# A change to a kernel

A Trainium2 kernel in Tile for eight cores. Each change is traced through the code before it is run; then its result is given, and at the end why.

## The reference

~~~python
import jax, jax.numpy as jnp
from jax import lax
import numpy as np
D_MODEL = 2048
BATCH = 1
SEQ = 512
DEPTH = 1
CONV_WIDTH = D_MODEL // 2
CONV_K = 3
HEAD_DIM = 128
ATTN_WIDTH = D_MODEL // 2
N_HEADS = ATTN_WIDTH // HEAD_DIM
D_FF = 4 * D_MODEL
BLOCK_Q = 128
EPS = 1e-6
SPLIT_SIZES = (CONV_WIDTH, CONV_WIDTH, CONV_WIDTH,
               ATTN_WIDTH, ATTN_WIDTH, ATTN_WIDTH,
               N_HEADS, D_MODEL, D_MODEL)
IN_COLS = sum(SPLIT_SIZES)
SPLIT_POINTS = tuple(int(v) for v in np.cumsum(SPLIT_SIZES)[:-1])
kernel_name = "hybrid_conv_fox_gated_block"
def rmsnorm(x, g):
    xf = x.astype(jnp.float32)
    y = xf * lax.rsqrt(jnp.mean(xf * xf, axis=-1, keepdims=True) + EPS)
    return (y * g.astype(jnp.float32)).astype(x.dtype)
def causal_dwconv(u, w):
    s = u.shape[1]
    up = jnp.pad(u, ((0, 0), (CONV_K - 1, 0), (0, 0)))
    y = w[0] * up[:, 0:s, :]
    for j in range(1, CONV_K):
        y = y + w[j] * up[:, j:j + s, :]
    return y
def forgetting_attention(q, k, v, log_f):
    b, s, h, d = q.shape
    nb = s // BLOCK_Q
    c = jnp.cumsum(log_f, axis=1).transpose(0, 2, 1)
    qh = q.transpose(0, 2, 1, 3)
    kh = k.transpose(0, 2, 1, 3)
    vh = v.transpose(0, 2, 1, 3)
    scale = float(d) ** -0.5
    q_blocks = qh.reshape(b, h, nb, BLOCK_Q, d).transpose(2, 0, 1, 3, 4)
    c_blocks = c.reshape(b, h, nb, BLOCK_Q).transpose(2, 0, 1, 3)
    k_pos = jnp.arange(s)
    def one_block(args):
        qb, cb, i = args
        logits = jnp.einsum('bhqd,bhkd->bhqk', qb, kh).astype(jnp.float32) * scale
        logits = logits + cb[..., :, None] - c[..., None, :]
        q_pos = i * BLOCK_Q + jnp.arange(BLOCK_Q)
        causal = k_pos[None, :] <= q_pos[:, None]
        logits = jnp.where(causal, logits, -jnp.inf)
        p = jax.nn.softmax(logits, axis=-1)
        return jnp.einsum('bhqk,bhkd->bhqd', p.astype(vh.dtype), vh)
    out = lax.map(one_block, (q_blocks, c_blocks, jnp.arange(nb)))
    return out.transpose(1, 0, 3, 2, 4).reshape(b, s, h * d)
def setup_float32(seed: int = 0) -> dict:
    key = jax.random.key(0)
    ks = jax.random.split(key, 14)
    nrm = jax.random.normal
    x = nrm(ks[0], (BATCH, SEQ, D_MODEL), jnp.float32)
    g_mix = 1.0 + 0.02 * nrm(ks[1], (DEPTH, D_MODEL), jnp.float32)
    w_in = nrm(ks[2], (DEPTH, D_MODEL, IN_COLS), jnp.float32) * D_MODEL ** -0.5
    b_f = 2.0 + 0.5 * nrm(ks[3], (DEPTH, N_HEADS), jnp.float32)
    b_gate = 0.02 * nrm(ks[4], (DEPTH, 2 * D_MODEL), jnp.float32)
    conv_w = nrm(ks[5], (DEPTH, CONV_K, CONV_WIDTH), jnp.float32) * CONV_K ** -0.5
    w_conv_out = nrm(ks[6], (DEPTH, CONV_WIDTH, D_MODEL), jnp.float32) * CONV_WIDTH ** -0.5
    w_attn_out = nrm(ks[7], (DEPTH, ATTN_WIDTH, D_MODEL), jnp.float32) * ATTN_WIDTH ** -0.5
    w_mix_out = nrm(ks[8], (DEPTH, D_MODEL, D_MODEL), jnp.float32) * D_MODEL ** -0.5
    g_mlp = 1.0 + 0.02 * nrm(ks[9], (DEPTH, D_MODEL), jnp.float32)
    w_ff1 = nrm(ks[10], (DEPTH, D_MODEL, D_FF), jnp.float32) * D_MODEL ** -0.5
    w_ff2 = nrm(ks[11], (DEPTH, D_FF, D_MODEL), jnp.float32) * D_FF ** -0.5
    g_final = 1.0 + 0.02 * nrm(ks[12], (D_MODEL,), jnp.float32)
    return {"x": x, "g_mix": g_mix, "w_in": w_in, "b_f": b_f, "b_gate": b_gate,
            "conv_w": conv_w, "w_conv_out": w_conv_out, "w_attn_out": w_attn_out,
            "w_mix_out": w_mix_out, "g_mlp": g_mlp, "w_ff1": w_ff1, "w_ff2": w_ff2,
            "g_final": g_final}
def reference_float32(x, g_mix, w_in, b_f, b_gate, conv_w, w_conv_out, w_attn_out,
              w_mix_out, g_mlp, w_ff1, w_ff2, g_final):
    b, s, _ = x.shape
    for l in range(DEPTH):
        h = rmsnorm(x, g_mix[l])
        z = jnp.einsum('bsd,dc->bsc', h, w_in[l])
        cb, cc, cv, q, k, v, f_logit, gate_c, gate_a = jnp.split(z, SPLIT_POINTS, axis=-1)
        conv_y = cb * causal_dwconv(cc * cv, conv_w[l])
        conv_branch = jnp.einsum('bsc,cd->bsd', conv_y, w_conv_out[l])
        log_f = jax.nn.log_sigmoid(f_logit.astype(jnp.float32) + b_f[l].astype(jnp.float32))
        attn = forgetting_attention(q.reshape(b, s, N_HEADS, HEAD_DIM),
                                    k.reshape(b, s, N_HEADS, HEAD_DIM),
                                    v.reshape(b, s, N_HEADS, HEAD_DIM), log_f)
        attn_branch = jnp.einsum('bsc,cd->bsd', attn, w_attn_out[l])
        gc = jax.nn.sigmoid(gate_c + b_gate[l, :D_MODEL])
        ga = jax.nn.sigmoid(gate_a + b_gate[l, D_MODEL:])
        merged = gc * conv_branch + ga * attn_branch
        x = x + jnp.einsum('bsd,de->bse', merged, w_mix_out[l])
        h = rmsnorm(x, g_mlp[l])
        u = jnp.square(jax.nn.relu(jnp.einsum('bsd,df->bsf', h, w_ff1[l])))
        x = x + jnp.einsum('bsf,fd->bsd', u, w_ff2[l])
    return rmsnorm(x, g_final)
_drawn_inputs = setup_float32
def setup_float32(seed=0):
    import zlib
    import numpy as np
    out = dict(_drawn_inputs(seed))
    spreads = {}
    factors = {'g_mix': 2.867, 'b_gate': 8.0, 'g_mlp': 11.716, 'g_final': 8.474}
    for name, (base, spread) in spreads.items():
        noise = np.random.default_rng([zlib.crc32(name.encode()), seed]).standard_normal(out[name].shape)
        drawn = base * np.exp(spread * noise) if base else spread * noise
        out[name] = __import__('jax').numpy.asarray(drawn.astype(out[name].dtype))
    for name, factor in factors.items():
        out[name] = (out[name] * factor).astype(out[name].dtype)
    return out
def setup_inputs():
    return {k: jnp.asarray(v).astype(jnp.bfloat16) for k, v in setup_float32(0).items()}
def reference(**inputs):
    out = reference_float32(**{k: v.astype(jnp.float32) for k, v in inputs.items()})
    return jax.tree.map(lambda v: v.astype(jnp.bfloat16), out)
~~~

## The kernel

This version passes the check below. Lines that stand in the diff are not repeated here, as marked.

~~~python
from contextlib import ExitStack
import concourse.bass as bass
from concourse import mybir
BF = mybir.dt.bfloat16
F32 = mybir.dt.float32
ACT = mybir.ActivationFunctionType
ALU = mybir.AluOpType
ET = mybir.EngineType
AX = mybir.AxisListType
C8 = ("core_a", "core_b", "hbm")
GROUPS = [list(range(8))]
D, S, KT = 2048, 512, 16
EPS = 1e-6
NEG = -1e30
NLE = "natural_log_exp_and_others"
SYNC = mybir.DependencyInfo(mybir.DependencyClass.Sync, mybir.DependencyReason.DATA)
def input_shard_spec():
    return {
        "x": (None, C8, None),
        "b_f": (None, C8),
        "conv_w": (None, None, C8),
        "w_conv_out": (None, None, C8),
        "w_attn_out": (None, None, C8),
# ... lines 24 to 30 stand in the diff
    out = outs[0]
    x = ins["x"][0]
    w_in = ins["w_in"][0].rearrange("(k p) c -> p k c", p=128)
    with (
        tc.sbuf_pool(name="const", bufs=1) as cp,
        tc.sbuf_pool(name="wts", bufs=1) as wp,
        tc.sbuf_pool(name="act", bufs=1) as ap,
        tc.sbuf_pool(name="tmp", bufs=3) as tp,
        tc.psum_pool(name="mm", bufs=1) as mmp,
        tc.psum_pool(name="att", bufs=4) as atp,
        tc.manual_schedule(engines={ET.PE, ET.Activation, ET.DVE, ET.SP}),
    ):
        banks = [mmp.tile([128, 512], F32, name=f"bank{i}") for i in range(4)]
        turn = iter(range(10**6))
        def bank():
            return banks[next(turn) % 4]
        def after(dma, ins):
            tc.add_manual_dep(dma.ins, ins.ins.name, SYNC, reason="load paced by compute")
        head = ap.tile([128, 4, 1024], BF, name="head", tag="gm0")
        xs = head[:, 0]
        vrow = cp.tile([16, 128], BF, name="vrow")
        vrow2 = cp.tile([9, 128], BF, name="vrow2")
        nc.sync.dma_start(out=xs, in_=x.rearrange("t (h c) -> (t h) c", h=2))
        nc.sync.dma_start(out=vrow[:], in_=ins["g_mix"][0].rearrange("(k p) -> k p", p=128))
        apid = nc.scalar.partition_id()
        pid = nc.sync.partition_id()
        def load_in(name, off, width, n):
            t = wp.tile([128, KT, width], BF, name=name, tag="w8" if n == 256 else "w4", bufs=2 if n == 256 else 6)
            loads.append(nc.sync.dma_start(out=t[:, :, 0:n], in_=w_in[:, :, bass.ds(pid * n + off, n)]))
            return t
        loads = []
        wgc = wp.tile([128, KT, 256], BF, name="wgc", tag="w8", bufs=2)
        for k in (0, 8):
            nc.scalar.dma_start(out=wgc[:, k:k + 4, :], in_=w_in[:, k:k + 4, bass.ds(apid * 256 + 6152, 256)])
        nc.scalar.preload_act_table_set(NLE)
        nc.sync.dma_start(out=wgc[:, 4:8, :], in_=w_in[:, 4:8, bass.ds(pid * 256 + 6152, 256)])
        bf_c = cp.tile([128, 1], BF, name="bf_c")
        gfin = cp.tile([128, 256], BF, name="gfin")
        xw = ap.tile([128, 2 * D], BF, name="xw", tag="gm1")[0:64, 0:D]
        idb = cp.tile([128, 128], BF, name="idb")
        nc.gpsimd.memset(idb[:], 0.0)
        nc.gpsimd.affine_select(out=idb[:], in_=idb[:], compare_op=ALU.not_equal, fill=1.0, base=0,
                                pattern=[[-1, 128]], channel_multiplier=1)
        idf = cp.tile([128, 128], F32, name="idf")
        onef = cp.tile([128, 128], F32, name="onef")
        upf = cp.tile([128, 128], F32, name="upf")
        maskb = cp.tile([128, 128], BF, name="maskb")
        bones = cp.tile([128, 128], F32, name="bones")
        pairs = cp.tile([128, 128], F32, name="pairs")
        zb = cp.tile([128, 512], BF, name="zb")
        epsc = cp.tile([128, 1], F32, name="epsc")
        nc.vector.memset(zb[:], 0.0)
        red2 = cp.tile([128, 64], F32, name="red2")
        nc.vector.tensor_reduce(out=red2[:], in_=idb[:].rearrange("p (t h) -> p t h", h=2), axis=AX.X, op=ALU.add)
        nc.vector.tensor_copy(pairs[:].rearrange("p (t h) -> p t h", h=2),
                              red2[:].unsqueeze(2).to_broadcast([128, 64, 2]))
        nc.vector.memset(epsc[:], EPS)
        nc.gpsimd.tensor_copy(idf[:], idb[:])
        nc.gpsimd.memset(onef[:], 1.0)
        nc.gpsimd.affine_select(out=upf[:], in_=onef[:], compare_op=ALU.is_ge, fill=0.0, base=0,
                                pattern=[[1, 128]], channel_multiplier=-1)
        nc.gpsimd.affine_select(out=maskb[:], in_=zb[:, 0:128], compare_op=ALU.is_ge, fill=NEG, base=0,
                                pattern=[[-1, 128]], channel_multiplier=1)
        def open_group(dsts):
            group = ExitStack()
            cc = group.enter_context(tc.collective(replica_groups=GROUPS, shared_outs=dsts, sems=len(dsts)))
            return group, cc, iter(cc.sems)
        def gather(grp, dst, src, pattern="R p f -> S p R f", **kw):
            _, cc, sems = grp
            s = next(sems)
            inc = cc.remote_dma_broadcast_einops(dst, src, remote_sem=s, repeat=pattern, **kw)
            cc.wait_inc(s, inc, acquire=[dst])
        def alltoall(grp, dst, src, pattern, sizes):
            _, cc, sems = grp
            s = next(sems)
            inc = cc.remote_dma_broadcast_einops(dst, src, remote_sem=s, rearrange=pattern, sizes=sizes)
            cc.wait_inc(s, inc, acquire=[dst])
        hT = ap.tile([128, 4, 8, 4, 64], BF, name="hT", tag="hx")
        KS = [[h * 8 + 2 * q + j for h in range(2) for j in range(2)] for q in range(4)]
        r1b = ap.tile([128, S], F32, name="r1b")
        r1s = ap.tile([128, S], F32, name="r1s")
        xo = ap.tile([64, 8, 256], BF, name="xo")
        g0 = open_group([hT[:, 0], hT[:, 1], hT[:, 2], hT[:, 3], r1b[:], xo[:]])
        def rstd(o, ss, n):
            t = tp.tile([128, n], F32, name="lnv", tag="lnv")
            nc.scalar.activation(out=t[:], in_=ss, func=ACT.Ln, bias=epsc[:], scale=1.0 / D)
            nc.scalar.activation(out=o, in_=t[:], func=ACT.Exp, scale=-0.5)
        vecs = cp.tile([128, 16], F32, name="vecs")
        ss1 = cp.tile([128, 1], F32, name="ss1")
        r1 = cp.tile([128, 1], F32, name="r1")
        def keep_busy(n, w=512):
            warm = bank()
            for _ in range(n):
                nc.tensor.matmul(warm[:, 0:w], lhsT=zb[:, 0:128], rhs=zb[:, 0:w], start=True, stop=True)
        keep_busy(5)
        vps = atp.tile([128, 16], BF, name="vps", tag="att")
        nc.tensor.transpose(vps[:], vrow[:], idb[0:16, 0:16])
        nc.vector.tensor_copy(vecs[:], vps[:])
        nc.scalar.activation(out=head[:, 1], in_=xs, func=ACT.Square, accum_out=ss1[:])
        evac = []
        for q in range(4):
            ps = atp.tile([128, 2, 128], BF, name="ps", tag="att")
            for j in range(2):
                nc.tensor.transpose(ps[:, j, :], xs[:, (2 * q + j) * 128:(2 * q + j + 1) * 128], idb[:])
            own = head[:, 2, q * 256:(q + 1) * 256].rearrange("p (j t) -> p j t", j=4)
            evac.append(nc.vector.tensor_tensor(
                out=own.rearrange("p (h j) t -> p h j t", h=2), in0=ps[:].rearrange("p j (t h) -> p h j t", h=2),
                in1=vecs[:].rearrange("p (h j) -> p h j", h=2)[:, :, 2 * q:2 * q + 2].unsqueeze(3).to_broadcast([128, 2, 2, 64]),
                op=ALU.mult))
            gather(g0, hT[:, q], own, "R p j t -> S p R j t")
            keep_busy(1, 256)
        rps = atp.tile([128, 1], F32, name="rps", tag="att")
        nc.tensor.matmul(rps[:], lhsT=pairs[:], rhs=ss1[:], start=True, stop=True)
        keep_busy(2)
        rstd(r1[:], rps[:], 1)
        dgr = cp.tile([128, 64], F32, name="dgr")
        nc.vector.tensor_scalar(out=dgr[:], in0=idf[:].rearrange("p (t h) -> p t h", h=2)[:, :, 0], scalar1=r1[:],
                                scalar2=None, op0=ALU.mult)
        rrow = atp.tile([128, 64], F32, name="rrow", tag="att")
        nc.tensor.matmul(rrow[:], lhsT=onef[:], rhs=dgr[:], start=True, stop=True)
        rown = cp.tile([128, 64], F32, name="rown")
        rsent = nc.scalar.copy(out=rown[:], in_=rrow[:])
        gather(g0, r1b[:].rearrange("p (r t) -> p r t", r=8), rown[:], "R p t -> S p R t")
        after(nc.sync.dma_start(out=wgc[:, 12:16, :], in_=w_in[:, 12:16, bass.ds(pid * 256 + 6152, 256)]), evac[0])
        wq = load_in("wq", 3072, 128, 128)
        after(loads[0], evac[3])
        for h in range(2):
            nc.sync.dma_start(
                out=vrow2[5 + 2 * h:7 + 2 * h, :],
                in_=ins["b_gate"][0][bass.ds(pid * 256 + h * D, 256)].rearrange("(m p) -> m p", p=128))
        nc.sync.dma_start(out=vrow2[0:2, :], in_=ins["g_mlp"][0].rearrange("(k p) -> k p", p=128))
        nc.sync.dma_start(out=vrow2[2:5, :], in_=ins["conv_w"][0])
        with nc.allow_non_contiguous_dma(reason="small"):
            nc.sync.dma_start(out=bf_c[:], in_=ins["b_f"][:, :].to_broadcast([128, 1]))
        wk = load_in("wk", 4096, 128, 128)
        after(loads[1], rsent)
        wv = load_in("wv", 5120, 130, 128)
        with nc.allow_non_contiguous_dma(reason="one column"):
            nc.sync.dma_start(out=wv[:, :, 128:129], in_=w_in[:, :, bass.ds(pid + 6144, 1)])
        nc.sync.dma_start(out=xw, in_=x)
        wcc = load_in("wcc", 1024, 128, 128)
# ... lines 172 to 200 stand in the diff
        def bcast_rows(dst, col):
            ps = atp.tile([128, 512], F32, name="bc", tag="att")
            for j in range(4):
                dg = tp.tile([128, 128], F32, name="dg", tag="dg", bufs=2)
                nc.vector.tensor_scalar(out=dg[:], in0=idf[:], scalar1=col[:, j:j + 1], scalar2=None, op0=ALU.mult)
                nc.tensor.matmul(ps[:, j * 128:(j + 1) * 128], lhsT=onef[:], rhs=dg[:], start=True, stop=True)
            nc.vector.tensor_copy(dst, ps[:])
        def proj(w, lo, t0=0, n=512, hook=(-1, None)):
            ps = bank()
            for k in range(KT):
                if k == hook[0]:
                    hook[1]()
                q, j = k // 4, k % 4
                last = nc.tensor.matmul(ps[:, 0:n], lhsT=w[:, KS[q][j], lo:lo + 128],
                                        rhs=hT[:, q, t0 // 64:(t0 + n) // 64, j, :], start=(k == 0), stop=(k == KT - 1))
            return ps, last
        gates = ap.tile([128, 4, S], F32, name="gates", tag="gu")
        def gate_out(ps, g, t0, n):
            t = tp.tile([128, S], F32, name="gt", tag="gt", bufs=2)
            nc.vector.tensor_tensor(out=t[:, 0:n], in0=ps[:, 0:n], in1=r1b[:, t0:t0 + n], op=ALU.mult)
            nc.scalar.activation(out=gates[:, g, t0:t0 + n], in_=t[:, 0:n], func=ACT.Sigmoid, bias=bgf[:, g:g + 1])
        hs = [ap.tile([128, 2, 4, S], BF, name=f"hs{i}", tag="t8", bufs=2) for i in range(2)]
        early = [bank() for m in range(2)]
        for q in range(4):
            for m in range(2):
                for j in range(4):
                    nc.tensor.matmul(early[m][:], lhsT=wgc[:, KS[q][j], m * 128:(m + 1) * 128], rhs=hT[:, q, :, j, :],
                                     start=(q + j == 0), stop=(q + j == 6))
            nc.vector.tensor_copy(hs[q // 2][:, q % 2].rearrange("p j (r t) -> p r j t", r=8), hT[:, q])
        qT = ap.tile([128, S], BF, name="qT")
        kT = ap.tile([128, S], BF, name="kT")
        ps, _ = proj(wq, 0)
        v2 = atp.tile([128, 9], BF, name="v2", tag="att")
        nc.tensor.transpose(v2[:], vrow2[:], idb[0:9, 0:9])
        nc.vector.tensor_copy(vec2[:], v2[:])
        nc.vector.tensor_copy(bff[:], bf_c[:])
        for m in range(2):
            gate_out(early[m], m, 0, 512)
        nc.scalar.preload_act_table_set(NLE)
        nc.vector.tensor_tensor(out=qT[:], in0=ps[:], in1=r1b[:], op=ALU.mult)
        nc.vector.tensor_tensor(out=r1s[:], in0=r1b[:], in1=r1b[:], op=ALU.mult)
        ps, _ = proj(wk, 0)
        nc.vector.tensor_tensor(out=kT[:], in0=ps[:], in1=r1b[:], op=ALU.mult)
        r1c = cp.tile([128, 4], F32, name="r1c")
        rcp = atp.tile([128, 4], F32, name="rcp", tag="att")
        for b in range(4):
            nc.tensor.matmul(rcp[:, b:b + 1], lhsT=r1b[:, b * 128:(b + 1) * 128], rhs=idf[:, 0:1], start=True, stop=True)
        nc.vector.tensor_copy(r1c[:], rcp[:])
        v = ap.tile([128, 4, 128], BF, name="v")
        fl = cp.tile([128, 4], F32, name="fl")
        for b in range(4):
            ps = bank()
            for k in range(KT):
                q, j = k // 4, k % 4
                nc.tensor.matmul(ps[:, 0:129], lhsT=hs[q // 2][:, q % 2, j, b * 128:(b + 1) * 128], rhs=wv[:, KS[q][j], 0:129],
                                 start=(k == 0), stop=(k == KT - 1))
            nc.vector.tensor_scalar(out=fl[:, b:b + 1], in0=ps[:, 128:129], scalar1=r1c[:, b:b + 1], scalar2=bff[:],
                                    op0=ALU.mult, op1=ALU.add)
            nc.vector.tensor_scalar(out=v[:, b, :], in0=ps[:, 0:128], scalar1=r1c[:, b:b + 1], scalar2=None, op0=ALU.mult)
        ga_all = [ap.tile([128, 8, 512], BF, name=f"ga_all{h}", tag=f"gm{h}") for h in range(2)]
        mg_all = [ap.tile([128, 8, 512], BF, name=f"mg_all{h}", tag="t8", bufs=2) for h in range(2)]
        mg = [ap.tile([128, 512], BF, name=f"mg{h}") for h in range(2)]
        h2 = [ap.tile([128, 512], BF, name=f"h2{h}") for h in range(2)]
        x2t = ap.tile([128, 4, 256], BF, name="x2t")
        x2r = ap.tile([128, 4, 256], BF, name="x2r")
        g1 = open_group([ga_all[0][:], ga_all[1][:]])
        nabs = cp.tile([128, 4], F32, name="nabs")
        nc.vector.scalar_tensor_tensor(out=nabs[:], in0=fl[:], scalar=-1.0, in1=fl[:], op0=ALU.mult, op1=ALU.min)
        ef = cp.tile([128, 4], F32, name="ef")
        nc.scalar.activation(out=ef[:], in_=nabs[:], func=ACT.Exp)
        lf = cp.tile([128, 4], F32, name="lf")
        nc.scalar.activation(out=lf[:], in_=ef[:], func=ACT.Ln, bias=1.0)
        logf = cp.tile([128, 4], F32, name="logf")
        nc.vector.scalar_tensor_tensor(out=logf[:], in0=fl[:], scalar=0.0, in1=lf[:], op0=ALU.min, op1=ALU.subtract)
        pref = cp.tile([128, 4], F32, name="pref")
        nc.vector.memset(pref[:, 0:1], 0.0)
        for j in range(1, 4):
            nc.vector.tensor_tensor(out=pref[:, j:j + 1], in0=pref[:, j - 1:j], in1=logf[:, j - 1:j], op=ALU.add)
        ca = [ap.tile([128, 2, 256], BF, name=f"ca{h}") for h in range(2)]
        ncb = ap.tile([128, S], F32, name="ncb")
        scale = float(128) ** -0.5
        def scores(bs):
            mid = []
            for b in bs:
                w = 128 * (b + 1)
                sp = atp.tile([128, 512], F32, name="sp", tag="att")
                nc.tensor.matmul(sp[:, 0:w], lhsT=qT[:, b * 128:(b + 1) * 128], rhs=kT[:, 0:w], start=True, stop=False)
                nc.tensor.matmul(sp[:, b * 128:w], lhsT=idb[:], rhs=maskb[:], start=False, stop=True)
                lg = tp.tile([128, 512], F32, name="lg", tag="lg", bufs=2)
                nc.vector.scalar_tensor_tensor(out=lg[:, 0:w], in0=sp[:, 0:w], scalar=scale, in1=ncb[:, 0:w],
                                               op0=ALU.mult, op1=ALU.add)
                nmx = tp.tile([128, 1], F32, name="nmx", tag="nmx")
                nc.vector.tensor_reduce(out=nmx[:], in_=lg[:, 0:w], axis=AX.X, op=ALU.max, negate=True)
                pe = tp.tile([128, 512], F32, name="pe", tag="pe", bufs=2)
                sm = tp.tile([128, 1], F32, name="sm", tag="sm")
                nc.scalar.activation(out=pe[:, 0:w], in_=lg[:, 0:w], func=ACT.Exp, bias=nmx[:], accum_out=sm[:])
                mid.append((w, pe, sm))
            out = []
            for w, pe, sm in mid:
                rs = tp.tile([128, 1], F32, name="rs", tag="rs")
                nc.vector.reciprocal(out=rs[:], in_=sm[:])
                pb = tp.tile([128, 512], BF, name="pb", tag="pb", bufs=2)
                nc.vector.tensor_scalar(out=pb[:, 0:w], in0=pe[:, 0:w], scalar1=rs[:], scalar2=None, op0=ALU.mult)
                out.append(pb)
            return out
        def weigh_t(b, pb):
            pt = atp.tile([128, 4, 128], BF, name="pt", tag="att")
            for j in range(b + 1):
                nc.tensor.transpose(pt[:, j, :], pb[:, j * 128:(j + 1) * 128], idb[:])
            pts = tp.tile([128, 4, 128], BF, name="pts", tag="pts", bufs=2)
            nc.vector.tensor_copy(pts[:, 0:b + 1, :], pt[:, 0:b + 1, :])
            return pts
        def weigh_v(b, pts):
            op = atp.tile([128, 512], F32, name="op", tag="att")
            for j in range(b + 1):
                last = nc.tensor.matmul(op[:, 0:128], lhsT=v[:, j, :], rhs=pts[:, j, :], start=(j == 0), stop=(j == b))
            nc.scalar.copy(out=ca[b // 2][:, 1, (b % 2) * 128:(b % 2 + 1) * 128], in_=op[:, 0:128])
            return last
        negc = cp.tile([128, 4], F32, name="negc")
        def running_sum():
            cps = atp.tile([128, 512], F32, name="cps", tag="att")
            nc.tensor.matmul(cps[:, 0:4], lhsT=upf[:], rhs=logf[:], start=True, stop=False)
            nc.tensor.matmul(cps[:, 0:4], lhsT=onef[:], rhs=pref[:], start=False, stop=True)
            nc.vector.tensor_scalar(out=negc[:], in0=cps[:, 0:4], scalar1=-1.0, scalar2=None, op0=ALU.mult)
        pcc, _ = proj(wcc, 0, hook=(10, running_sum))
        tcc = tp.tile([128, S], F32, name="tcc", tag="gt", bufs=2)
        bcast_rows(ncb[:], negc)
        pb0, pb1 = scores((0, 1))
        nc.vector.tensor_tensor(out=tcc[:], in0=pcc[:], in1=r1s[:], op=ALU.mult)
        u = ap.tile([128, S + 2], F32, name="u")
        nc.vector.memset(u[:, 0:2], 0.0)
        y = ap.tile([128, S], F32, name="y")
        pcv, _ = proj(wcv, 0)
        p0 = weigh_t(0, pb0)
        p1 = weigh_t(1, pb1)
        pb2, pb3 = scores((2, 3))
        nc.vector.tensor_tensor(out=u[:, 2:S + 2], in0=pcv[:], in1=tcc[:], op=ALU.mult)
        nc.vector.tensor_scalar(out=y[:], in0=u[:, 0:S], scalar1=convf[:, 0:1], scalar2=None, op0=ALU.mult)
        for j in (1, 2):
            nc.vector.scalar_tensor_tensor(out=y[:], in0=u[:, j:S + j], scalar=convf[:, j:j + 1], in1=y[:],
                                           op0=ALU.mult, op1=ALU.add)
        nc.vector.tensor_tensor(out=y[:], in0=y[:], in1=r1b[:], op=ALU.mult)
        pcb, _ = proj(wcb, 0)
        weigh_v(0, p0)
        weigh_v(1, p1)
        p2 = weigh_t(2, pb2)
        p3 = weigh_t(3, pb3)
        for h in range(2):
            nc.vector.tensor_tensor(out=ca[h][:, 0, :], in0=pcb[:, h * 256:(h + 1) * 256],
                                    in1=y[:, h * 256:(h + 1) * 256], op=ALU.mult)
        gather(g1, ga_all[0][:], ca[0][:].rearrange("p a t -> p (a t)"))
        ga0, _ = proj(wga, 0)
        weigh_v(2, p2)
        lpv = weigh_v(3, p3)
        pick = cp.tile([8, 128], BF, name="pick")
        nc.vector.tensor_copy(pick[:].rearrange("c (d t) -> c d t", d=8), idb[0:8, 0:8].unsqueeze(2).to_broadcast([8, 8, 16]))
        gps = atp.tile([128, 256], F32, name="gps", tag="att")
        nc.tensor.matmul(gps[:], lhsT=pick[:], rhs=grow[:], start=True, stop=True)
        nc.vector.tensor_copy(gfin[:], gps[:])
        gather(g1, ga_all[1][:], ca[1][:].rearrange("p a t -> p (a t)"))
        gate_out(ga0, 2, 0, 512)
# ... lines 362 to 369 stand in the diff
        for h in range(2):
            for m in range(2):
                br = []
                for a, w in ((0, wco), (1, wao)):
                    ps = bank()
                    for k in range(8):
                        last = nc.tensor.matmul(ps[:, 0:256], lhsT=w[:, k, m * 128:(m + 1) * 128],
                                                rhs=ga_all[h][:, k, a * 256:(a + 1) * 256], start=(k == 0), stop=(k == 7))
                    t = tp.tile([128, 256], F32, name="brt", tag="s1", bufs=5)
                    nc.vector.tensor_tensor(out=t[:], in0=ps[:, 0:256], in1=gates[:, 2 * a + m, h * 256:(h + 1) * 256],
                                            op=ALU.mult)
# ... lines 381 to 387 stand in the diff
                ps = bank()
                for i in range(4):
                    nc.tensor.matmul(ps[:, i * 64:(i + 1) * 64], lhsT=xo[:, 4 * h + i, m * 128:(m + 1) * 128],
                                     rhs=idb[0:64, 0:64], start=(i == 0), stop=False)
                for k in range(KT):
                    last = nc.tensor.matmul(ps[:, 0:256], lhsT=wmx[:, k, m * 128:(m + 1) * 128],
                                            rhs=mg_all[h][:, k // 2, (k % 2) * 256:(k % 2 + 1) * 256],
                                            start=False, stop=(k == KT - 1))
                fed = nc.vector.tensor_scalar(out=h2[h][:, m * 256:(m + 1) * 256], in0=ps[:, 0:256], scalar1=gmf[:, m:m + 1],
                                        scalar2=None, op0=ALU.mult)
                xb = tp.tile([128, 256], BF, name="xb", tag="xb", bufs=4)
                nc.scalar.copy(out=xb[:], in_=ps[:, 0:256])
# ... lines 400 to 406 stand in the diff
                for i in range(2):
                    nc.tensor.transpose(pt[:, i, :], xb[:, i * 128:(i + 1) * 128], idb[:])
# ... lines 409 to 485 stand in the diff
        def norm(b, grp):
            yg, s3 = y3s[b], s3s[b]
            pss3 = atp.tile([128, 8], F32, name="pss3", tag="att")
            nc.tensor.matmul(pss3[:, 0:1], lhsT=bones[:], rhs=s3[:], start=True, stop=True)
            r3 = tp.tile([128, 1], F32, name="r3", tag="r3")
            rstd(r3[:], pss3[:, 0:1], 1)
            fin = ap.tile([128, 256], BF, name=f"fin{b}")
# ... lines 493 to 523 stand in the diff
~~~

## The check

Each version is built for the chip and then run in the instruction-level simulator with its race detector on. The run must end, and the outputs must be finite and agree with the reference within bounds. A version can fail by a data race, a semaphore race, a deadlock, NaN or inf, wrong values, a read of memory that it has not written, or a refusal by the build. The simulator fills memory that was never written with NaN and refuses most reads of bytes that still belong to an earlier tile. Tile gives a tile its slot at its first write; tiles of one tag take their slots in the order in which the code first writes them, while other ready work may be reordered; a deadlock over slots is found when the kernel is built.

## Change 1, to the kernel above

~~~diff
--- before.py
+++ after.py
@@ -24,7 +24,6 @@
         "w_mix_out": (None, None, C8),
         "g_mlp": (None, C8),
         "w_ff1": (None, None, C8),
-        "w_ff2": (None, C8, None),
     }
 def kernel(tc, ins, outs):
     nc = tc.nc
@@ -172,29 +171,28 @@
         wcv = load_in("wcv", 2048, 128, 128)
         wcb = load_in("wcb", 0, 128, 128)
         wga = load_in("wga", 8200, 256, 256)
-        wco = wp.tile([128, 8, 256], BF, name="wco")
-        nc.sync.dma_start(out=wco[:], in_=ins["w_conv_out"][0].rearrange("(k p) c -> p k c", p=128))
-        wao = wp.tile([128, 8, 256], BF, name="wao")
-        nc.sync.dma_start(out=wao[:], in_=ins["w_attn_out"][0].rearrange("(k p) c -> p k c", p=128))
-        wmx = wp.tile([128, 16, 256], BF, name="wmx")
-        nc.sync.dma_start(out=wmx[:], in_=ins["w_mix_out"][0].rearrange("(k p) c -> p k c", p=128))
+        wbr = wp.tile([128, 32, 256], BF, name="wbr", tag="wbr")
+        wco, wao, wmx = wbr[:, 0:8], wbr[:, 8:16], wbr[:, 16:32]
+        nc.sync.dma_start(out=wco, in_=ins["w_conv_out"][0].rearrange("(k p) c -> p k c", p=128))
+        nc.sync.dma_start(out=wao, in_=ins["w_attn_out"][0].rearrange("(k p) c -> p k c", p=128))
+        nc.sync.dma_start(out=wmx, in_=ins["w_mix_out"][0].rearrange("(k p) c -> p k c", p=128))
         grow = cp.tile([8, 256], BF, name="grow")
         nc.sync.dma_start(out=grow[:], in_=ins["g_final"][:].rearrange("(c f) -> c f", c=8))
-        wf1 = wp.tile([128, 2, 16, 512], BF, name="wf1")
-        wf1s = ins["w_ff1"][0].rearrange("(k p) (a c) -> p a k c", p=128, a=2)
-        def load_f1(a, i, n):
-            return nc.sync.dma_start(out=wf1[:, a, i:i + n, :], in_=wf1s[:, a, i:i + n, :])
+        gown = cp.tile([128, 256], BF, name="gown")
+        nc.sync.dma_start(out=gown[:], in_=ins["g_final"][bass.ds(pid * 256, 256)].unsqueeze(0).to_broadcast([128, 256]))
+        wf1 = [wp.tile([128, 16, 256], BF, name=f"wf1_{a}", tag="f1", bufs=4) for a in range(4)]
+        wf1s = ins["w_ff1"][0].rearrange("(k p) (a c) -> p a k c", p=128, a=4)
+        def load_f1(i):
+            a, k = i // 2, i % 2 * 8
+            return nc.sync.dma_start(out=wf1[a][:, k:k + 8, :], in_=wf1s[:, a, k:k + 8, :])
         for i in range(3):
-            load_f1(0, 4 * i, 4)
+            load_f1(i)
         alltoall(g0, xo[:], xw, "R t (S f) -> S t R f", dict(S=8, R=8))
         g0[0].close()
         red = cp.tile([128, 16], F32, name="red")
         nc.vector.tensor_reduce(out=red[:], in_=idf[:].rearrange("p (c t) -> p t c", c=8), axis=AX.X, op=ALU.add)
         nc.vector.tensor_copy(bones[:].rearrange("p (c t) -> p c t", c=8),
                               red[:].unsqueeze(1).to_broadcast([128, 8, 16]))
-        wide = cp.tile([128, 240], BF, name="wide")
-        nc.vector.memset(wide[:], 0.0)
-        nc.vector.tensor_copy(wide[:, 112:128], red[:])
         bff = cp.tile([128, 1], F32, name="bff")
         vec2 = cp.tile([128, 9], F32, name="vec2")
         gmf, convf, bgf = vec2[:, 0:2], vec2[:, 2:5], vec2[:, 5:9]
@@ -362,8 +360,8 @@
         ga1, _ = proj(wga, 128)
         gate_out(ga1, 3, 0, 512)
         nc.scalar.preload_act_table_set(NLE)
-        after(load_f1(0, 12, 4), lpv)
-        after(load_f1(1, 0, 4), lpv)
+        after(load_f1(3), lpv)
+        after(load_f1(4), lpv)
         g1[0].close()
         x2_t = ap.tile([128, 2, 8, 512], BF, name="x2_t", tag="hx")
         g2 = open_group([mg_all[0][:], mg_all[1][:], x2_t[:, 0], x2_t[:, 1], x2r[:]])
@@ -381,7 +379,7 @@
                     br.append(t)
                 last = nc.vector.tensor_tensor(out=mg[h][:, m * 256:(m + 1) * 256], in0=br[0][:], in1=br[1][:], op=ALU.add)
             gather(g2, mg_all[h][:], mg[h][:])
-            after(load_f1(1, 4 + 4 * h, 4), last)
+            after(load_f1(5 + h), last)
         xbs = []
         for h in range(2):
             for m in range(2):
@@ -400,7 +398,7 @@
                 xbs.append((h, m, xb))
             gather(g2, x2_t[:, h], h2[h][:])
             if h == 0:
-                after(load_f1(1, 12, 4), fed)
+                after(load_f1(7), fed)
         def residual_rows():
             for h, m, xb in xbs:
                 pt = atp.tile([128, 2, 128], BF, name="x2p", tag="att")
@@ -409,77 +407,104 @@
                 nc.vector.tensor_copy(x2t[:, 2 * h:2 * h + 2, m * 128:(m + 1) * 128], pt[:])
             alltoall(g2, x2r[:], x2t[:], "R (S t) b f -> S (R t) b f", dict(S=8, R=8, t=16))
             g2[0].close()
-        uT = ap.tile([128, 8, S], BF, name="uT", tag="gu")
-        def up(h, hooks={}):
-            for f in range(8):
-                if f in hooks:
-                    hooks[f]()
-                ps = bank()
-                for k in range(KT):
-                    last = nc.tensor.matmul(ps[:, 0:256], lhsT=wf1[:, f // 4, k, (f % 4) * 128:(f % 4 + 1) * 128],
-                                            rhs=x2_t[:, h, k // 2, (k % 2) * 256:(k % 2 + 1) * 256],
-                                            start=(k == 0), stop=(k == KT - 1))
-                t = tp.tile([128, 256], F32, name="rl", tag="s1", bufs=5)
-                nc.scalar.activation(out=t[:], in_=ps[:, 0:256], func=ACT.Relu)
-                nc.vector.tensor_tensor(out=uT[:, f, h * 256:(h + 1) * 256], in0=t[:], in1=t[:], op=ALU.mult)
-            return last
-        po = [ap.tile([128, 2, D], BF, name=f"po{h}", tag=f"gm{h}") for h in range(2)]
+        uT = ap.tile([128, 4, 8, 128], BF, name="uT", tag="gu")
+        def up(f, h):
+            ps = bank()
+            for k in range(KT):
+                nc.tensor.matmul(ps[:, 0:256], lhsT=wf1[f // 2][:, k, (f % 2) * 128:(f % 2 + 1) * 128],
+                                 rhs=x2_t[:, h, k // 2, (k % 2) * 256:(k % 2 + 1) * 256],
+                                 start=(k == 0), stop=(k == KT - 1))
+            t = tp.tile([128, 2, 128], F32, name="rl", tag="s1", bufs=5)
+            nc.scalar.activation(out=t[:].rearrange("p b t -> p (b t)"), in_=ps[:, 0:256], func=ACT.Relu)
+            nc.vector.tensor_tensor(out=uT[:, 2 * h:2 * h + 2, f, :], in0=t[:], in1=t[:], op=ALU.mult)
+        wf2s = ins["w_ff2"][0].rearrange("(k p) c -> p k c", p=128)
+        wf2, wf2c = [], []
+        for i in range(4):
+            t = wp.tile([128, 1, D], BF, name=f"wf2_{i}", tag="w4", bufs=6)
+            d = nc.sync.dma_start(out=t[:], in_=wf2s[:, bass.ds(pid * 8 + i, 1), :])
+            if i == 0:
+                after(d, fed)
+            wf2.append(t[:, 0, :])
+        for i in range(2):
+            t = wp.tile([128, 2, D], BF, name=f"wf2_{4 + i}", tag="w8", bufs=2)
+            nc.sync.dma_start(out=t[:], in_=wf2s[:, bass.ds(pid * 8 + 4 + 2 * i, 2), :])
+            wf2 += [t[:, 0, :], t[:, 1, :]]
+        def load_columns(a):
+            t = wp.tile([128, 16, 256], BF, name=f"wf2c_{a}", tag="f1", bufs=4)
+            for k in (0, 8):
+                nc.sync.dma_start(out=t[:, k:k + 8, :], in_=wf2s[:, 16 * a + k:16 * a + k + 8, bass.ds(pid * 256, 256)])
+            wf2c.append(t)
+        ss = cp.tile([128, 4], F32, name="ss")
+        r2 = cp.tile([128, 4], F32, name="r2")
+        ssp = cp.tile([128, 1], F32, name="ssp")
+        ssg = cp.tile([128, 8], F32, name="ssg")
+        r2c = cp.tile([128, 1], F32, name="r2c")
+        def inverse(o, i):
+            n = o.shape[1]
+            t = tp.tile([128, 4], F32, name="ms", tag="ms")
+            nc.vector.tensor_scalar(out=t[:, 0:n], in0=i, scalar1=1.0 / D, scalar2=EPS, op0=ALU.mult, op1=ALU.add)
+            nc.vector.reciprocal(out=o, in_=t[:, 0:n])
+        def squares(o, i):
+            sq = tp.tile([128, 256], F32, name="sq", tag="s1", bufs=5)
+            nc.scalar.activation(out=sq[:], in_=i, func=ACT.Square, accum_out=o)
+        def mlp_scale():
+            pss = atp.tile([128, 8], F32, name="pss", tag="att")
+            nc.tensor.matmul(pss[:, 0:4], lhsT=bones[:], rhs=ss[:], start=True, stop=True)
+            inverse(r2[:], pss[:, 0:4])
+            sc = cp.tile([128, 1], F32, name="sc")
+            nc.vector.tensor_reduce(out=sc[:], in_=ssg[:], axis=AX.X, op=ALU.add)
+            inverse(r2c[:], sc[:])
         lo = [ap.tile([128, 2, D], BF, name=f"lo{h}", tag="t8", bufs=2) for h in range(2)]
         pr = [lo[h][:, 0].rearrange("p (r f) -> p r f", r=8) for h in range(2)]
         fall = [lo[h][:, 1] for h in range(2)]
-        def down(b, grp, pieces, hooks={}):
+        ut3 = wp.tile([128, 8, 8, 128], BF, name="ut3", tag="wbr")
+        steps = [(f, h) for h in range(2) for f in range(4)] + [(f, h) for a in (2, 3) for h in range(2) for f in (2 * a, 2 * a + 1)]
+        for i, (f, h) in enumerate(steps):
+            if i == 1:
+                residual_rows()
+                g3 = open_group([ssg[:], ut3[:], pr[0], pr[1], fall[0]])
+            up(f, h)
+            if i == 4:
+                squares(ssp[:], x2t[:, 3, :])
+                gather(g3, ssg[:].unsqueeze(2), ssp[:], "R p f -> S p R f")
+            if i == 7:
+                for b in range(4):
+                    squares(ss[:, b:b + 1], x2r[:, b, :])
+            if i == 10:
+                mlp_scale()
+            if i in (5, 7, 11, 15):
+                load_columns(len(wf2c))
+        gather(g3, ut3[:], uT[:, 3], "R p f t -> S p R f t")
+        po = [ap.tile([128, 2, D], BF, name=f"po{h}", tag=f"gm{h}") for h in range(2)]
+        hi = ap.tile([128, 4 * D], BF, name="hi", tag="hx")
+        pr.append(hi[:, 0:D].rearrange("p (r f) -> p r f", r=8))
+        fall.append(hi[:, D:2 * D])
+        last_in = hi[:, 2 * D:2 * D + 8 * 258].rearrange("p (r f) -> p r f", r=8)
+        last_out = po[1][:, 1]
+        def down(b, grp, hooks={}):
             p = po[b // 2][:, b % 2]
             for c in range(4):
                 if c in hooks:
                     hooks[c]()
-                halves = 2 if pieces == 4 and c == 3 else 1
-                w = 512 // halves
-                for i in range(halves):
-                    ps = bank()
-                    lo, hi = c * 512 + i * w, c * 512 + (i + 1) * w
-                    for f in range(8):
-                        nc.tensor.matmul(ps[:, 0:w], lhsT=uT[:, f, b * 128:(b + 1) * 128], rhs=wf2[f][:, lo:hi],
-                                         start=(f == 0), stop=(f == 7))
-                    if (c + i) % 2:
-                        nc.scalar.copy(out=p[:, lo:hi], in_=ps[:, 0:w])
-                    else:
-                        nc.vector.tensor_copy(p[:, lo:hi], ps[:, 0:w])
-                if pieces == 4:
-                    alltoall(grp, pr[b][:, c * 512:(c + 1) * 512], p[:, c * 512:(c + 1) * 512],
-                             "R (S t) f -> S (R t) f", dict(S=8, R=8, t=16))
-            if pieces == 1:
-                alltoall(grp, pr[b], p, "R (S t) f -> S (R t) f", dict(S=8, R=8, t=16))
-            if not pieces:
-                alltoall(grp, pr[b], p.rearrange("p (c f) -> p c f", c=8), "R (S t) c f -> S (c t) R f",
-                         dict(S=8, R=8, t=16))
-        ss = cp.tile([128, 4], F32, name="ss")
-        r2 = cp.tile([128, 4], F32, name="r2")
-        def mlp_squares():
-            for b in range(4):
-                sq2 = tp.tile([128, 256], F32, name="sq2", tag="s1", bufs=5)
-                nc.scalar.activation(out=sq2[:], in_=x2r[:, b, :], func=ACT.Square, accum_out=ss[:, b:b + 1])
-        def mlp_scale():
-            pss = atp.tile([128, 8], F32, name="pss", tag="att")
-            nc.tensor.matmul(pss[:, 0:4], lhsT=bones[:], rhs=ss[:], start=True, stop=True)
-            t = tp.tile([128, 4], F32, name="ms", tag="ms")
-            nc.vector.tensor_scalar(out=t[:], in0=pss[:, 0:4], scalar1=1.0 / D, scalar2=EPS, op0=ALU.mult, op1=ALU.add)
-            nc.vector.reciprocal(out=r2[:], in_=t[:])
+                ps = bank()
+                for f in range(8):
+                    nc.tensor.matmul(ps[:], lhsT=uT[:, b, f, :], rhs=wf2[f][:, c * 512:(c + 1) * 512],
+                                     start=(f == 0), stop=(f == 7))
+                if c % 2:
+                    nc.scalar.copy(out=p[:, c * 512:(c + 1) * 512], in_=ps[:])
+                else:
+                    nc.vector.tensor_copy(p[:, c * 512:(c + 1) * 512], ps[:])
+            alltoall(grp, pr[b], p.rearrange("p (c f) -> p c f", c=8), "R (S t) c f -> S (c t) R f",
+                     dict(S=8, R=8, t=16))
         y3s, s3s = {}, {}
         def total(b):
-            if b >= 2:
-                pa = atp.tile([128, 256], F32, name="pa", tag="att")
-                for c in range(8):
-                    nc.tensor.matmul(pa[:], lhsT=wide[:, 112 - 16 * c:240 - 16 * c],
-                                     rhs=pr[b][:, c * 256:(c + 1) * 256], start=(c == 0), stop=(c == 7))
-            else:
-                pa = tp.tile([128, 256], F32, name="pa", tag="s1", bufs=5)
-                nc.vector.tensor_reduce(out=pa[:], in_=pr[b].rearrange("p r f -> p f r"), axis=AX.X, op=ALU.add)
+            pa = tp.tile([128, 256], F32, name="pa", tag="s1", bufs=5)
+            nc.vector.tensor_reduce(out=pa[:], in_=pr[b].rearrange("p r f -> p f r"), axis=AX.X, op=ALU.add)
             y3 = tp.tile([128, 256], F32, name="y3", tag="s1", bufs=5)
             nc.vector.scalar_tensor_tensor(out=y3[:], in0=pa[:], scalar=r2[:, b:b + 1], in1=x2r[:, b, :],
                                            op0=ALU.mult, op1=ALU.add)
             s3 = tp.tile([128, 1], F32, name="s3", tag="s3")
-            sq3 = tp.tile([128, 256], F32, name="sq3", tag="s1", bufs=5)
-            nc.scalar.activation(out=sq3[:], in_=y3[:], func=ACT.Square, accum_out=s3[:])
+            squares(s3[:], y3[:])
             yg = tp.tile([128, 256], F32, name="yg", tag="yg", bufs=2)
             nc.vector.tensor_tensor(out=yg[:], in0=y3[:], in1=gfin[:], op=ALU.mult)
             y3s[b], s3s[b] = yg, s3
@@ -493,31 +518,40 @@
             nc.vector.tensor_scalar(out=fin[:], in0=yg[:], scalar1=r3[:], scalar2=None, op0=ALU.mult)
             gather(grp, fall[b], fin[:], "R (c t) f -> S (R t) (c f)", sizes=dict(R=8, c=8, t=16))
             nc.sync.dma_start(out=out[0, b * 128:(b + 1) * 128, :], in_=fall[b])
-        wf2 = []
-        wf2s = ins["w_ff2"][0].rearrange("(k p) c -> p k c", p=128)
-        for i in range(4):
-            t = wp.tile([128, 1, D], BF, name=f"wf2_{i}", tag="w4", bufs=6)
-            d = nc.sync.dma_start(out=t[:], in_=wf2s[:, i:i + 1, :])
-            if i == 0:
-                after(d, fed)
-            wf2.append(t[:, 0, :])
+        down(0, g3)
+        down(1, g3, {2: lambda: total(0)})
+        g3[0].close()
+        g4 = open_group([pr[2], fall[1], fall[2], last_in[0:64], last_in[64:128]])
+        norm(0, g3)
+        down(2, g4, {2: lambda: total(1)})
+        ps = bank()
+        for k in range(64):
+            if k == 8:
+                norm(1, g4)
+            if k == 24:
+                total(2)
+            if k == 48:
+                norm(2, g4)
+            nc.tensor.matmul(ps[:, 0:256], lhsT=ut3[:, k // 8, k % 8, :], rhs=wf2c[k // 16][:, k % 16, :],
+                             start=(k == 0), stop=(k == 63))
+        y3 = tp.tile([128, 256], F32, name="y3", tag="s1", bufs=5)
+        nc.vector.scalar_tensor_tensor(out=y3[:], in0=ps[:, 0:256], scalar=r2c[:], in1=x2t[:, 3, :],
+                                       op0=ALU.mult, op1=ALU.add)
+        mine = hi[:, 3 * D + 512:3 * D + 770]
+        squares(mine[:, 256:258].bitcast(F32), y3[:])
+        nc.vector.tensor_tensor(out=mine[:, 0:256], in0=y3[:], in1=gown[:], op=ALU.mult)
         for i in range(2):
-            t = wp.tile([128, 2, D], BF, name=f"wf2_{4 + i}", tag="w8", bufs=2)
-            nc.sync.dma_start(out=t[:], in_=wf2s[:, 4 + 2 * i:6 + 2 * i, :])
-            wf2 += [t[:, 0, :], t[:, 1, :]]
-        up(0, {1: residual_rows})
-        g3 = open_group([pr[0], pr[1], fall[0]])
-        mlp_squares()
-        up(1, {2: mlp_scale})
-        hi = ap.tile([128, 2, 2, D], BF, name="hi", tag="hx")
-        pr += [hi[:, 0, h] for h in range(2)]
-        fall += [hi[:, 1, h] for h in range(2)]
-        down(0, g3, 0)
-        down(1, g3, 0, {1: lambda: total(0), 3: lambda: norm(0, g3)})
-        g3[0].close()
-        g4 = open_group([pr[2], *(pr[3][:, c * 512:(c + 1) * 512] for c in range(4)), fall[1], fall[2], fall[3]])
-        down(2, g4, 1, {1: lambda: total(1), 3: lambda: norm(1, g4)})
-        down(3, g4, 4, {2: lambda: total(2), 3: lambda: norm(2, g4)})
-        total(3)
-        norm(3, g4)
+            gather(g4, last_in[64 * i:64 * i + 64], mine[64 * i:64 * i + 64], "R p f -> S p R f")
+        for i in range(2):
+            rows = slice(64 * i, 64 * i + 64)
+            s3 = tp.tile([128, 1], F32, name="s3", tag="s3")
+            nc.vector.tensor_reduce(out=s3[rows], in_=last_in[rows, :, 256:258].bitcast(F32).rearrange("p r o -> p o r"),
+                                    axis=AX.X, op=ALU.add)
+            t = tp.tile([128, 1], F32, name="lnv", tag="lnv")
+            nc.scalar.activation(out=t[rows], in_=s3[rows], func=ACT.Ln, bias=epsc[rows], scale=1.0 / D)
+            r3 = tp.tile([128, 1], F32, name="r3", tag="r3")
+            nc.scalar.activation(out=r3[rows], in_=t[rows], func=ACT.Exp, scale=-0.5)
+            nc.vector.tensor_scalar(out=last_out[rows].rearrange("p (r f) -> p r f", r=8), in0=last_in[rows, :, 0:256],
+                                    scalar1=r3[rows], scalar2=None, op0=ALU.mult)
+            nc.sync.dma_start(out=out[0, 384 + 64 * i:448 + 64 * i, :], in_=last_out[rows])
         g4[0].close()
~~~

### Trace

1. Hunks, in order.
- Spec: `w_ff2` loses its shard entry, so each core sees all of it.
- Weights: `wco`, `wao`, `wmx` become views of `wbr` (new tag `wbr`); `gown` is added; `wf1` becomes four tiles of tag `f1`, bufs 4; `load_f1` takes one index; `wide` goes.
- Three hunks renumber the `load_f1` calls.
- MLP: `uT` becomes [128, 4, 8, 128]; `up(f, h)` does one step; the `wf2` loads move up and index by `pid`; `load_columns`, `squares`, `inverse`, `ssp`, `ssg`, `r2c` and `ut3` are new; `hi` becomes flat and holds `last_in` and `mine`; `down` and `total` lose their variants.
- Tail: block 3 is computed by columns from gathered `ut3`; g3 and g4 change members; `norm(0, g3)` follows `g3[0].close()`.

2. Space. `wbr` is 32·256·2 = 16384 bytes, against 4096 + 4096 + 8192 before. `wf1` is 4·8192 = 32768 bytes, the same as before. `gown` adds 512 bytes and `wide` gives back 480. `hi`, `x2_t` and `hT` are 16384 bytes each. Growth is a few small columns, so no sum is needed.

3. Do the f1 loads cover all the weights? Calls are 0, 1, 2, then 3, 4, then 5, 6, then 7. With `a, k = i // 2, i % 2 * 8`, these give a = 0..3, each with k = 0 and 8. `up` reads `wf1[f // 2][:, k, (f % 2) * 128:...]`; f = 5 reads tile 2, columns 128..255, which is column block 5 of the shard. Complete and correctly placed.

4. Can `f1` reuse deadlock or overwrite? `steps` is i 0..3: f 0..3, h 0; i 4..7: f 0..3, h 1; i 8..11: f 4, 5, 4, 5; i 12..15: f 6, 7, 6, 7. Tile 0 is last read at i = 5, tile 1 at 7, tile 2 at 11, tile 3 at 15. `if i in (5, 7, 11, 15): load_columns(len(wf2c))` follows `up` each time, so every load depends only on earlier PE work. The SP loads before them wait for `fed` or for projection weights already consumed. No cycle.

5. Do the other slots free in time? `w4` has six projection tiles, then four `wf2` tiles; `w8` has `wgc`, `wga`, then two. All their readers precede `fed`'s last assignment. `ut3` takes `wbr` after the last `wmx` matmul, which is coded before the steps. `uT` follows `gates`, `lo` follows `mg_all`, and `hi` follows `x2_t`, whose readers end at i = 15 before g4 opens.

6. Are the `w_ff2` rows right? `bass.ds(pid * 8 + i, 1)` takes rows (8·pid + i)·128, and the two pair loads start at 8·pid + 4 and + 6. That yields f = 0..7 of the core's 1024 hidden units. It matches the `w_ff1` column shard.

7. Is block 3 complete? `ut3[:, k // 8, k % 8, :]` is hidden chunk k, from core k // 8. `wf2c[k // 16][:, k % 16, :]` is row chunk k of columns 256·pid onward. At k = 0, 31, 63 these are (0,0)/(0,0), (3,7)/(1,15), (7,7)/(3,15). The sources were written in `up` through `uT[:, 2 * h:2 * h + 2, f, :]`, with h = 1 filling block 3. One accumulation runs over 64 matmuls, start at 0 and stop at 63. `norm` and `total` inside it call no `bank()`, and `pss3` comes from `atp`. No other group touches the bank.

8. Is the scale right? `squares(ssp[:], x2t[:, 3, :])` sums the core's 256 columns per token at i = 4, after `residual_rows()` at i = 1. `ssg` gathers eight sums, `sc` adds them, and `r2c` is 1/(mean + EPS), the square of the norm factor, as squared ReLU needs. The residual `x2t[:, 3, :]` has the same token and column layout as the PSUM result.

9. Do `hi` regions overlap? `pr[2]` is 0..2047, `fall[2]` 2048..4095, `last_in` 4096..6159, and `mine` 6656..6913. They are disjoint. `last_out` is `po[1][:, 1]`; `down` runs only for b = 0..2, which never touches it.

10. Is the packed sum legal? `mine[:, 256:258].bitcast(F32)` starts at byte 2·6912 = 13824, a multiple of 4. In `last_in` the pair sits at 8192 + 516r + 512, again a multiple of 4, as the Trainium skill's operand alignment rule asks. The reduce reads eight fp32 values per row. The low half of an fp32, moved as bfloat16, can have a NaN pattern; the gather shows no arithmetic or cast on it, so the bytes should survive. Whether a simulator check interprets those halves is not shown. This remains a risk.

11. Final rows. For i = 0 and 1, `rows` start at partitions 0 and 64. `s3`, `t` and `r3` are written on exactly the rows then read. `last_out` receives 8·256 = 2048 values per token, and `out[0, 384 + 64 * i:...]` covers 384..511. `gown` is `g_final` at columns 256·pid, the columns of `mine`. The broadcast repeats the source only, which the Trainium skill's DMA rules permit.

12. Removed branches of `total`: block 2 now uses `alltoall` with "R (S t) c f -> S (c t) R f". The result has partition (c t) and free (r, f), so the DVE reduction over r suits every block. Nothing reads `wide` any more. `s1` holds `pa`, `y3` and `sq`, three of five slots per call, all consumed before reuse. `yg` has two slots: `norm(0, g3)` precedes `total(1)`, and `norm(1, g4)` at k = 8 precedes `total(2)` at k = 24.

13. Semaphore counts. g3 has five destinations and five uses: `ssg`, `ut3`, `pr[0]`, `pr[1]`, `fall[0]`. g4 has five: `pr[2]`, `fall[1]`, `fall[2]` and two halves of `last_in`. Each use takes its own `next(sems)`, in the same order on every core.

14. Is `norm(0, g3)` after `g3[0].close()` a fault? It takes g3's fifth semaphore after the context's exit and after g4 opens. Until now every use preceded its close. If exit returned the semaphores, g4 could share one. The printed lines show neither what exit emits nor when numbers are returned. The iterator still yields a distinct semaphore and `fall[0]` was declared at g3's opening. The Trainium skill does not say. The question stays open, and it would surface as a semaphore race or a refusal.

15. Weighing. Shapes, slots, indices and mathematics all close. Two risks depend on behaviour that is not shown: the late use of g3, and the fp32 sum carried in bfloat16 halves. The riskiest new access fully visible is the reuse of `f1` by `wf2c`, closed by `if i in (5, 7, 11, 15)`. The forecast is a pass, with the late g3 use as the main doubt.

Verdict before the run: it passes the check (chance of passing: 62 in 100).

### Result

The version produced NaN or inf.

~~~text
concourse.bass_interp.WorkerFailure: Worker process crashed during simulation: 4 (exit code 1), 6 (exit code 1), 8 (exit code 1)
Worker 4 raised bass_rust.NonfiniteError: hi_1259 has 1 nan elements, 0.006056201550387597%
(The other workers' errors are in this exception's `raised`, and on stderr.)
~~~

## Trying a fix

Step 10 named the risk: `hi_1259` has one NaN in 0.006056201550387597% of its elements, so 16512 = 64·258, one half gather of `mine`. A bfloat16 half of the fp32 sum forms the NaN. The repair needs two finite bfloat16 values, rounded sum and remainder, added again after the gather.

~~~diff
--- before.py
+++ after.py
@@ -539,5 +539,8 @@
                                        op0=ALU.mult, op1=ALU.add)
         mine = hi[:, 3 * D + 512:3 * D + 770]
-        squares(mine[:, 256:258].bitcast(F32), y3[:])
+        own3 = tp.tile([128, 1], F32, name="own3", tag="s3")
+        squares(own3[:], y3[:])
+        nc.vector.tensor_copy(mine[:, 256:257], own3[:])
+        nc.vector.tensor_tensor(out=mine[:, 257:258], in0=own3[:], in1=mine[:, 256:257], op=ALU.subtract)
         nc.vector.tensor_tensor(out=mine[:, 0:256], in0=y3[:], in1=gown[:], op=ALU.mult)
         for i in range(2):
@@ -546,6 +549,8 @@
             rows = slice(64 * i, 64 * i + 64)
             s3 = tp.tile([128, 1], F32, name="s3", tag="s3")
-            nc.vector.tensor_reduce(out=s3[rows], in_=last_in[rows, :, 256:258].bitcast(F32).rearrange("p r o -> p o r"),
+            parts = tp.tile([128, 2], F32, name="parts", tag="ms")
+            nc.vector.tensor_reduce(out=parts[rows], in_=last_in[rows, :, 256:258].rearrange("p r o -> p o r"),
                                     axis=AX.X, op=ALU.add)
+            nc.vector.tensor_reduce(out=s3[rows], in_=parts[rows], axis=AX.X, op=ALU.add)
             t = tp.tile([128, 1], F32, name="lnv", tag="lnv")
             nc.scalar.activation(out=t[rows], in_=s3[rows], func=ACT.Ln, bias=epsc[rows], scale=1.0 / D)
~~~

Both packed columns become finite bfloat16 numbers; rounding the remainder leaves a relative error near 2^-17 in the sum. The 258-column layout and gather counts stay the same. `own3` shares tag `s3` and `parts` fits in tag `ms`, so no space is added and their readers precede reuse. The doubt left is a fault that the NaN hid, above all the late use of g3 from step 14. Chance of passing: 84 in 100.

The patched version passed the check.

The run confirms that bfloat16 columns holding finite values pass the check, and that `norm(0, g3)` after the close is no fault there; the patched version was not run on a chip. The patch quiets the check: the old bytes were read back only as fp32. It gives up the exact sum, with a relative error of at most about 2^-17. "The repair needs two finite bfloat16 values" is too strong: an fp32 gather of its own, like that of `ssp` into `ssg`, should also serve. The percentage is one element in the 16512 of the tested view; the whole tile `hi` has 128 · 8192 elements.

## Why change 1 failed

The deciding rule comes from the message: data is tested for finiteness in the dtype of the view, whatever its bytes mean to their reader. The access that raised it is likely the send, but the message does not name it.

Before the change the final sums of squares stayed on their core: `squares`' predecessor wrote fp32 `s3`, and `norm` added it through `bones` into PSUM. The fp32 values that did travel, such as `rown` into `r1b`, went through F32 views.

On a chip only the checker objects: both sides of the copy are bfloat16, no cast is printed, and the only reader of the pair, the `tensor_reduce`, views it as F32 (not run).

The trace in hindsight. Step 10 stopped short. It argued from surviving bytes and left "Whether a simulator check interprets those halves is not shown" as an open risk, although the check lists "NaN or inf" among its failures and `mine` and `last_in` are BF views. Counting would have turned the risk into a forecast. The low half of an fp32 reads as NaN for 254 of 65536 patterns, and there are 8 · 128 = 1024 sums, so about four NaNs are expected and the chance of none is about 2 %.

Step 14's main doubt, `norm(0, g3)` after `g3[0].close()`, stands unchanged in the patched version, so it was no fault under this check.

To carry over. When a change packs fp32 values into bfloat16 columns and moves them through a bfloat16 view, count how many halves are likely to read as NaN or inf: this simulator's finiteness check judges the view's dtype, even if every byte arrives intact.
